# A change to a kernel

A Trainium2 kernel in Tile. Each change is traced through the code before it is run; then its result is given, and at the end why.

## The inputs

From the reference program:

~~~python
D_MODEL = 1024
BATCH = 1
SEQ = 512
DEPTH = 1
N_HEADS_A = 8
HEAD_DIM = 64
WIDTH_A = N_HEADS_A * HEAD_DIM
KV_RANK = 128
IDX_HEADS = 8
IDX_DIM = 64
TOPK_MAX = 256
N_HEADS_B = 8
WIDTH_B = N_HEADS_B * HEAD_DIM
BLOCK_Q = 128
N_BUCKETS = 32
MAX_EXACT = N_BUCKETS // 2
MAX_DISTANCE = 128
ATTN_SCALE = HEAD_DIM ** -0.5
IDX_SCALE = (IDX_HEADS ** -0.5) * (IDX_DIM ** -0.5)
N_GROUPS = 4
EXPERTS_PER_GROUP = 8
N_EXPERTS = N_GROUPS * EXPERTS_PER_GROUP
D_EXPERT = 256
TOP_K_INNER = 2
PLE_DIM = 256
EPS = 1e-6
_COLS = [
    ("q_a", WIDTH_A),
    ("c_kv", KV_RANK),
    ("q_idx", IDX_HEADS * IDX_DIM),
    ("k_idx", IDX_DIM),
    ("w_idx", IDX_HEADS),
    ("qkv_b", 3 * WIDTH_B),
    ("gate_a", D_MODEL),
    ("gate_b", D_MODEL),
]
IN_COLS = sum(c for _, c in _COLS)
DEPTH_2 = 2
GRID_W = 64
CTX_LEN = 256
N_MIXERS = 3
ROPE_BASE = 10000.0
Q_BLOCK = 128
N_MOD = 6
MLA_HEADS = 8
MLA_NOPE = 128
MLA_ROPE = 64
MLA_V = 128
MLA_Q_RANK = 384
MLA_KV_RANK = 256
def setup_inputs(seed=0):
    out = dict(first_inputs(seed))
    for name, value in second_inputs(seed + 1).items():
        if name != "x":
            out[name + "_2"] = value
    return out
def setup_inputs(seed=0):
    import zlib
    import numpy as np
    out = dict(_drawn_inputs(seed))
    spreads = {}
    factors = {'kv_norm': 2.857,
     'b_r1': 8.0,
     'b_r2': 6.365,
     'ple_norm': 5.958,
     'ctx_2': 3.842,
     'norm1_w_2': 6.856,
     'norm2_w_2': 6.493,
     'mla_q_norm_w_2': 8.0,
     'mla_kv_norm_w_2': 8.0,
     'mla_qn_w_2': 8.0,
     'mla_qr_w_2': 8.0,
     'mla_kn_w_2': 8.0,
     'mla_kr_w_2': 8.0,
     'hg_o_norm_w_2': 8.0}
    for name, (base, spread) in spreads.items():
        noise = np.random.default_rng([zlib.crc32(name.encode()), seed]).standard_normal(out[name].shape)
        drawn = base * np.exp(spread * noise) if base else spread * noise
        out[name] = jnp.asarray(drawn.astype(out[name].dtype))
    for name, factor in factors.items():
        out[name] = (out[name] * factor).astype(out[name].dtype)
    return out
~~~

## The kernel

This version passes the check below. Parts that the changes do not touch are left out, as marked.

~~~python
import math
from contextlib import ExitStack
import numpy as np
import concourse.bass as bass
import concourse.tile as tile
from concourse import mybir
F32 = mybir.dt.float32
F32R = mybir.dt.float32r
BF = mybir.dt.bfloat16
I32 = mybir.dt.int32
U32 = mybir.dt.uint32
AF = mybir.ActivationFunctionType
# ... lines 13 to 17 left out
S = 512
SC = 256
NT = S + SC
# ... lines 21 to 87 left out
def open_wp(k, raw=3, side="left"):
    k.RB = raw
    k.wp_pool = k.pool(name="wp", bufs=1, side=side)
# ... lines 91 to 150 left out
def lin(k, wh, wl, kc, xh, xl, outs, first=True, last=True):
    nc = k.nc
    for c in range(kc):
        for ps, sl in outs:
            nc.tensor.matmul(ps, wh[:, c], xh[:, c, sl], start=first and c == 0, stop=False)
            nc.tensor.matmul(ps, wh[:, c], xl[:, c, sl], start=False, stop=False)
        for ps, sl in outs:
            nc.tensor.matmul(ps, wl[:, c], xh[:, c, sl], start=False, stop=last and c == kc - 1)
def rsqrt(k, pool, out, src, scale):
    m = pool.tile([128, 16], F32, name="rsm", tag="rsm")[:, :out.shape[-1]]
    k.nc.vector.tensor_scalar(m, src, scale, EPS, op0=ALU.mult, op1=ALU.add)
    return rsqrt_of(k, pool, out, m)
def rsqrt_of(k, pool, out, m):
    nc = k.nc
    t = pool.tile([128, 16], F32, name="rst", tag="rst")[:, :out.shape[-1]]
    nc.scalar.activation(t, m, AF.Ln)
    nc.scalar.activation(out, t, AF.Exp, scale=-0.5)
    nc.vector.tensor_mul(out=t, in0=out, in1=out)
    nc.vector.tensor_mul(out=t, in0=t, in1=m)
    nc.vector.tensor_scalar(t, t, -0.5, 1.5, op0=ALU.mult, op1=ALU.add)
    return nc.vector.tensor_mul(out=out, in0=out, in1=t)
def rstd_sum(k, pool, x, kc, n, tag="", bufs=2):
    ss = pool.tile([128, n], F32, name="ss" + tag, tag="ss")
    for c in range(kc):
        add_square(k, pool, ss, x[:, c], c == 0, tag=tag, bufs=bufs)
    return ss
def add_square(k, pool, ss, x, first, scale=1.0, tag="", bufs=2, eng=None):
    nc = k.nc
    eng = eng or nc.vector
    if first:
        nc.scalar.activation(ss, x, AF.Square, scale=scale)
    else:
        sq = pool.tile([128, x.shape[-1]], F32, name="sq" + tag, tag="sq", bufs=bufs)
        nc.scalar.activation(sq, x, AF.Square, scale=scale)
        eng.tensor_tensor(out=ss, in0=ss, in1=sq, op=ALU.add)
def rstd_bcast(k, pool, psp, x, kc, n, width, tag=""):
    nc = k.nc
    nt = n // 128
    ss = rstd_sum(k, pool, x, kc, n, tag)
    pt = psp.tile([128, 512], F32, name="pst" + tag, tag="b")
    for t in range(nt):
        nc.tensor.matmul(pt[:, 2 * t:2 * t + 2], ss[:, t * 128:(t + 1) * 128], k.ones[:, :2], start=True, stop=True)
    r = pool.tile([128, 16], F32, name="r" + tag, tag="r")
    rsqrt(k, pool, r[:, :2 * nt], pt[:, :2 * nt], 1.0 / width)
    return [bcast(k, psp, r[:, 2 * t0:], min(nt - t0, 4)) for t0 in range(0, nt, 4)]
def bcast(k, psp, r, nt):
    pb = psp.tile([128, 512], F32, name="psb", tag="b")
    for t in range(nt):
        k.nc.tensor.matmul(pb[:, t * 128:(t + 1) * 128], r[:, 2 * t:2 * t + 1].to_broadcast([128, 128]),
                           cst(k, "ident"), start=True, stop=True)
    return pb[:, :nt * 128]
def split_to(k, hi, lo, src):
    nc = k.nc
    nc.scalar.copy(out=hi, in_=src)
    nc.vector.tensor_sub(out=lo, in0=src, in1=hi.bitcast(F32))
def norm_gain(k, pool, psp, x, n, gname, hi, lo, keep=None, tag=""):
    nc = k.nc
    pbs = rstd_bcast(k, pool, psp, x, 8, n, float(D), tag)
    for c in range(8):
        t = keep[:, c] if keep is not None else pool.tile([128, n], F32, name="nt" + tag, tag="nt")
        o = 0
        for pb in pbs:
            w = pb.shape[-1]
            nc.vector.scalar_tensor_tensor(t[:, o:o + w], x[:, c, o:o + w], vec(k, gname, c), pb,
                                           op0=ALU.mult, op1=ALU.mult)
            o += w
        if hi is not None:
            split_to(k, hi[:, c], lo[:, c], t)
def attention(k, x):
    nc, tc, I = k.nc, k.tc, k.I
    full = slice(0, S)
    with k.pool(name="gt", bufs=1, side="right") as gp:
        GT = gp.tile([128, 16, S], F32, name="GT")
        with k.pool(name="at", bufs=1) as ap, k.pool(name="adr", bufs=1, space=DRAM) as dr:
            st = attn_proj(k, x, ap, dr, GT)
            op = k.pool(name="ao", bufs=1, side="right")
            ot = op.__enter__()
            oa, ob = ot.tile([128, 4, S], F32, name="oa"), ot.tile([128, 4, S], F32, name="ob")
            last = attn_heads(k, st, oa, ob)
        with ExitStack() as es:
# ... lines 231 to 236 stand in the diff
                split_to(k, obH[:, j], obL[:, j], ob[:, j])
            with tc.issue_after(last[0].ins), tc.issue_after(last[1].ins):
                for m in range(8):
                    nc.scalar.activation(GT[:, 2 * m:2 * m + 2], GT[:, 2 * m:2 * m + 2], AF.Sigmoid)
                log_exp_table(k)
            gs = wstream(k, I["wbr"], range(16), 4)
            for m in range(8):
                for i, (oH, oL) in enumerate(((oaH, oaL), (obH, obL))):
                    _, wh, wl = next(gs)
                    py = pp.tile([128, S], F32, name="py")
                    lin(k, wh, wl, 4, oH, oL, [(py, full)])
                    nc.vector.tensor_mul(out=GT[:, 2 * m + i], in0=py, in1=GT[:, 2 * m + i])
# ... lines 249 to 255 stand in the diff
                    cs = slice(c, c + 4)
                    lin(k, wh[:, cs], wl[:, cs], 4, mH[:, cs], mL[:, cs], [(po, full)], c == 0, c == 4)
                    if c == 0 and m:
                        k.router.add(x, m - 1)
                nc.vector.tensor_add(out=x[:, m], in0=po, in1=x[:, m])
            k.router.add(x, 7)
        op.__exit__(None, None, None)
class Router:
    SQ = 144
    def __init__(self, k, pool):
# ... lines 266 to 280 stand in the diff
        for t in range(4):
            ts = slice(t * 128, (t + 1) * 128)
            nc.tensor.matmul(self.pr[:, t * 36:t * 36 + 36], x[:, c, ts], self.w[:, c], start=c + t == 0, stop=False,
                             skip_group_check=True)
        for t in range(4) if c > 5 else ():
            ts = slice(t * 128, (t + 1) * 128)
            self.last = nc.tensor.matmul(self.pr[:, self.SQ + 2 * t:self.SQ + 2 * t + 2], self.ss[:, ts],
                                         self.k.ones[:, :2], start=False, stop=c + t == 10, skip_group_check=True)
class Banks:
    def __init__(self, ps, tag, bufs):
        self.ps, self.tag, self.bufs = ps, tag, bufs
    def tile(self, shape, dt, name, tag=None):
        return self.ps.tile([128, 512], F32, name="bk_" + self.tag, tag=self.tag, bufs=self.bufs)
def attn_proj(k, x, ap, dr, GT):
    nc, tc, I = k.nc, k.tc, k.I
    full = slice(0, S)
    T = lambda name, *sh: ap.tile([128, *sh], F32, name=name)
    ckvT, qaT, qbT, kbT, vb = T("ckvT", S), T("qaT", 4, S), T("qbT", 4, S), T("kbT", 4, S), T("vb", 4, 512)
    cn, wuk, wuv, wi = T("cn", 4, 128), T("wuk", 4, 128), T("wuv", 8, 64), T("wi", 4, 8)
    acc = [None] + [T(f"acc{t}", (t + 1) * 128) for t in range(1, 4)]
    scr = dr.tile([128, 8, 640], F32, name="scr")
    with ExitStack() as es:
        Q = lambda name, bufs=1, **kw: es.enter_context(k.pool(name=name, bufs=bufs, **kw))
        hp, ps = Q("hp"), Q("aps", space=PSUM)
        mm = Banks(ps, "mm", 3)
        bank = lambda: ps.tile([128, 512], F32, name="ps_w", tag="w", bufs=2)
        hH, hL = hp.tile([128, 8, S], F32R, name="hH"), hp.tile([128, 8, S], F32R, name="hL")
        kiT, qiT = hp.tile([128, S], F32, name="kiT"), hp.tile([128, 4, S], F32, name="qiT")
        with k.pool(name="np", bufs=2) as wk, k.pool(name="tp", bufs=2) as tp:
            rb = tp.tile([32, 8], F32, name="rb", bufs=1)
            nc.gpsimd.dma_start(out=rb, in_=I["rel_bias"])
            t5 = tp.tile([32, 640], F32, name="t5", bufs=1)
            nc.gpsimd.dma_start(out=t5, in_=I["t5"])
            for h in range(8):
                fb = tp.tile([128, 640], F32, name="fb")
                for o, w in ((0, 320), (320, 320)):
                    pb = bank()
                    nc.tensor.matmul(pb[:, :w], rb[:, h:h + 1].to_broadcast([32, 128]), t5[:, o:o + w],
                                     start=True, stop=True)
                    nc.vector.tensor_copy(out=fb[:, o:o + w], in_=pb[:, :w])
                nc.gpsimd.dma_start(out=scr[:, h], in_=fb)
            nc.gpsimd.dma_start(out=wuk, in_=I["wuk"])
            nc.gpsimd.dma_start(out=wuv, in_=I["wuv"])
            norm_gain(k, wk, mm, x, S, "attn_norm", hH, hL)
            ws = wstream(k, I["win"], range(35), 8)
            def proj(n):
                for _ in range(n):
                    m, wh, wl = next(ws)
                    p = mm.tile(None, None, None)
                    lin(k, wh, wl, 8, hH, hL, [(p, full)])
                    if m == 0:
                        wiT = wk.tile([8, S], F32, name="wiT", tag="sq")
                        nc.scalar.activation(wiT, p[:8], AF.Copy, scale=IDX_SCALE)
                        pw = bank()
                        for t in range(4):
                            nc.tensor.transpose(pw[:, t * 8:t * 8 + 8], wiT[:, t * 128:(t + 1) * 128],
                                                cst(k, "ident")[:8, :8])
                        nc.vector.tensor_copy(out=wi, in_=pw[:, :32].rearrange("p (a b) -> p a b", a=4))
                    elif m == 1:
                        nc.scalar.copy(out=kiT, in_=p)
                    elif m < 6:
                        nc.scalar.copy(out=qiT[:, m - 2], in_=p)
                    elif m == 6:
                        raw = wk.tile([128, 1, S], F32, name="craw", tag="sq")
                        nc.scalar.copy(out=raw[:, 0], in_=p)
                        pb, = rstd_bcast(k, wk, mm, raw, 1, S, 128.0, "c")
                        nc.vector.scalar_tensor_tensor(ckvT, raw[:, 0], vec(k, "kv_norm"), pb,
                                                       op0=ALU.mult, op1=ALU.mult)
                    elif m < 11:
                        nc.scalar.activation(qaT[:, m - 7], p, AF.Copy, scale=0.125)
                    elif m < 15:
                        nc.scalar.activation(qbT[:, m - 11], p, AF.Copy, scale=0.125)
                    elif m < 19:
                        nc.scalar.copy(out=kbT[:, m - 15], in_=p)
                    else:
                        nc.scalar.copy(out=GT[:, m - 19], in_=p)
            proj(6)
            for t in range(3, 0, -1):
                n = (t + 1) * 128
                for h in range(8):
# ... lines 361 to 373 left out
                for _ in range(16):
# ... lines 375 to 382 left out
            for half in range(2):
                pv = [bank(), bank()]
                raw = [k.wp.tile([128, k.RN], F32, tag="raw", name="raw", bufs=k.RB) for _ in range(2)]
# ... lines 386 to 401 left out
def attn_heads(k, st, oa, ob):
    nc, tc, I = k.nc, k.tc, k.I
# ... lines 404 to 407 left out
    with k.pool(name="awk", bufs=2) as wk, k.pool(name="ahp", bufs=1, space=PSUM) as ps:
# ... lines 409 to 443 left out
            nc.vector.reciprocal(sm, sm)
            for t in range(3, -1, -1):
                o = slice(TO[t], TO[t] + (t + 1) * 128)
                nc.gpsimd.tensor_scalar(lg[:, o], lg[:, o], sm[:, t:t + 1], 1.0, op0=ALU.mult, op1=ALU.mult)
            return lg, last
        def dsa2(h, lg, _):
            r0 = 64 * (h % 2)
            pT = wk.tile([128, W], F32, name="pT", bufs=1)
            for js in ((0,), (1, 3), (2,)):
                pt = bank()
                for j in js:
                    o = JO[j] - JO[js[0]]
                    for t in range(j, 4):
                        nc.tensor.transpose(pt[:, o + (t - j) * 128:o + (t - j + 1) * 128],
                                            lg[:, TO[t] + j * 128:TO[t] + (j + 1) * 128], ident)
                n = sum(512 - 128 * j for j in js)
                nc.vector.tensor_copy(out=pT[:, JO[js[0]]:JO[js[0]] + n], in_=pt[:, :n])
            px = bank()
            for j in range(4):
                nc.tensor.matmul(px[:, j * 128:], cn[:, j], pT[:, JO[j]:JO[j] + 512 - 128 * j], start=j == 0, stop=j == 3)
            oT = wk.tile([128, S], F32, name="oT", bufs=1)
            nc.scalar.copy(out=oT, in_=px)
            nc.tensor.matmul(px[r0:r0 + 64], wuv[:, h], oT, start=True, stop=True)
            nc.vector.tensor_copy(out=oa[r0:r0 + 64, h // 2], in_=px[r0:r0 + 64])
        BK = ((0, 512), (512, 512), (1024, 256))
        two = lambda a, o, d: bass.AP(tensor=a.tensor, offset=a[:, o:o + 1].offset, ap=[list(a.ap[0]), [d, 2], [1, 128]])
        zat = lambda pz, j, o, n: pz[(0, 1, 2, 1)[j]][:, JO[j] % 512 + o:JO[j] % 512 + o + n]
        def sb1(h):
            r0 = 64 * (h % 2)
            pz = []
            ab = wk.tile([128, W], F32, name="ab")
            sp = wk.tile([128, W], F32, name="sp")
            for (o, n), js in zip(BK, ((0,), (1, 3), (2,))):
                p = ps.tile([128, 512], F32, name="ps_z", tag="z", bufs=4)
                pz.append(p)
                for j in js:
                    nc.tensor.matmul(p[:, JO[j] - o:JO[j] - o + 512 - 128 * j],
                                     kbT[r0:r0 + 64, h // 2, j * 128:(j + 1) * 128], qbT[r0:r0 + 64, h // 2, j * 128:],
                                     start=j < 3, stop=True, skip_group_check=j == 3)
                nc.scalar.activation(ab[:, o:o + n], p[:, :n], AF.Abs)
            nc.scalar.activation(ab, ab, AF.Exp, scale=-1.0)
            nc.scalar.activation(ab, ab, AF.Ln, bias=1.0)
            for (o, n), p in zip(BK, pz):
                nc.vector.scalar_tensor_tensor(sp[:, o:o + n], p[:, :n], 0.0, ab[:, o:o + n], op0=ALU.max, op1=ALU.add)
            for o, d in ((0, 512), (896, 128)):
                nc.gpsimd.tensor_tensor(out=two(sp, o, d), in0=two(sp, o, d),
                                        in1=cst(k, "sbmask")[:, None, :].to_broadcast([128, 2, 128]), op=ALU.mult)
            return pz, sp
        def sb2(h, po, pz, sp):
            r0 = 64 * (h % 2)
            for j in range(3, -1, -1):
                for jj in range(3, j - 1, -1):
                    n = 512 - 128 * jj
                    nc.tensor.matmul(zat(pz, j, (jj - j) * 128, n), cst(k, "tri") if jj == j else k.nones,
                                     sp[:, JO[jj]:JO[jj] + n], start=False, stop=jj == j, skip_group_check=True)
            at = wk.tile([128, W], F32, name="at", tag="ab")
            neg = cst(k, "sbneg")
            for (o, n), p, d in zip(BK, pz, (None, 384, None)):
                if d is None:
                    nc.vector.tensor_add(out=p[:, :128], in0=p[:, :128], in1=neg)
                else:
                    nc.vector.tensor_add(out=two(p, 0, d), in0=two(p, 0, d),
                                         in1=neg[:, None, :].to_broadcast([128, 2, 128]))
                last = nc.scalar.activation(at[:, o:o + n], p[:, :n], AF.Exp)
            for j in range(3, -1, -1):
                nc.tensor.matmul(po[r0:r0 + 64, j * 128:], vb[:, j, h * 64:h * 64 + 64],
                                 at[:, JO[j]:JO[j] + 512 - 128 * j], start=j == 3, stop=j == 0, skip_group_check=True)
            return last
        d, s = [dsa1(0), dsa1(1)], sb1(0)
        for h in range(8):
            dsa2(h, *d[h])
            if h < 6:
                d.append(dsa1(h + 2))
            s_next = sb1(h + 1) if h < 7 else None
            if h % 2 == 0:
                po = ps.tile([128, 512], F32, name="ps_o", tag="o", bufs=1)
            last = sb2(h, po, *s)
            if h % 2:
                nc.scalar.copy(out=ob[:, h // 2], in_=po)
            s = s_next
# ... lines 524 to 529 stand in the diff
    ident = cst(k, "ident")
# ... lines 531 to 539 stand in the diff
        bank = lambda tag, bufs: ps.tile([128, 512], F32, name="mps_" + tag, tag=tag, bufs=bufs)
# ... lines 541 to 555 stand in the diff
        tokF, wS, rS = slot[:, 0], slot[:, 1], slot[:, 2]
        with k.pool(name="mr", bufs=1) as rp:
            f2 = lambda name, *sh: rp.tile([128, *sh], F32, name=name)
            hnt = [rp.tile([128, D], F32, name="hnt", bufs=4) for t in range(4)]
            nc.gpsimd.dma_start(out=br, in_=I["br"].partition_broadcast(128))
            nc.gpsimd.dma_start(out=iota, in_=I["iota"].partition_broadcast(128))
            rsqrt(k, rp, r, pr[:, Router.SQ:Router.SQ + 8], 1.0 / D)
            lg = f2("lg", 4, 36)
            for t in range(4):
                V.scalar_tensor_tensor(lg[:, t], pr[:, t * 36:t * 36 + 36], r[:, 2 * t:2 * t + 1], br,
                                       op0=ALU.mult, op1=ALU.add)
            bc = lambda a, n: a[:, :, None].to_broadcast([128, 4, n])
            row = lambda a, n: a[:, None, :].to_broadcast([128, 4, n])
            g4, e32 = lg[:, :, 0:4], lg[:, :, 4:36].rearrange("p t (g i) -> p t g i", g=4)
            def first_max(v, n, rank, name):
                mx, eq, fr, oh = f2(name + "m", 4), f2(name + "e", 4, n), f2(name + "f", 4), f2(name + "o", 4, n)
                V.reduce_max(mx, v, axis=AX.X)
                V.tensor_tensor(out=eq, in0=v, in1=bc(mx, n), op=ALU.is_equal)
                V.tensor_mul(out=eq, in0=eq, in1=row(rank, n))
                V.reduce_max(fr, eq, axis=AX.X)
                V.tensor_tensor(out=oh, in0=eq, in1=bc(fr, n), op=ALU.is_equal)
                return mx, oh
            gm, goh = first_max(g4, 4, cst(k, "rank4"), "g")
            ge = f2("ge", 4, 4)
            V.tensor_sub(out=ge, in0=g4, in1=bc(gm, 4))
            exp = nc.scalar.activation(ge, ge, AF.Exp)
            for t in range(4):
                h = hnt[t]
                for q in range(2):
                    pt = bank("t", 2)
                    for c in range(4):
                        with tc.issue_after(k.router.last.ins):
                            nc.tensor.transpose(pt[:, c * 128:(c + 1) * 128], x[:, 4 * q + c, t * 128:(t + 1) * 128],
                                                ident)
                    with tc.issue_after(exp.ins) if t > 1 else ExitStack():
                        nc.scalar.copy(out=h[:, q * 512:(q + 1) * 512], in_=pt)
                nc.sync.dma_start(out=hn[t * 128:(t + 1) * 128], in_=h)
            em = f2("em", 4, 4, 8)
            V.tensor_mul(out=em, in0=e32, in1=goh[:, :, :, None].to_broadcast([128, 4, 4, 8]))
            e8 = f2("e8", 4, 8)
            V.reduce_sum(e8, em.rearrange("p t g i -> p t i g"), axis=AX.X)
            v1, o1 = first_max(e8, 8, cst(k, "rank8"), "p")
            e8b = f2("e8b", 4, 8)
            V.scalar_tensor_tensor(e8b, o1, -3e38, e8, op0=ALU.mult, op1=ALU.add)
            v2, o2 = first_max(e8b, 8, cst(k, "rank8"), "q")
            A = f2("A", 2, 4, 32)
            for i, o in enumerate((o1, o2)):
                V.tensor_mul(out=A[:, i].rearrange("p t (g i) -> p t g i", g=4),
                             in0=goh[:, :, :, None].to_broadcast([128, 4, 4, 8]),
                             in1=o[:, :, None, :].to_broadcast([128, 4, 4, 8]))
            At = rp.tile([128, 4, 32], BF, name="At")
            V.tensor_add(out=At, in0=A[:, 0], in1=A[:, 1])
            pp = bank("t", 2)
            for t in range(4):
                for v in range(t + 1):
                    nc.tensor.matmul(pp[:, t * 32:t * 32 + 32], k.strib if v == t else k.onesb, At[:, v],
                                     start=v == 0, stop=v == t)
            Ai, w2 = f2("Ai", 2, 4, 2, 32), f2("w2", 2, 4, 2)
            At_, R = [rp.tile([128, 2, 4, w], F32R, name=n) for n, w in (("At_", 32), ("R", 128))]
            for i in range(2):
                V.tensor_mul(out=At_[:, i], in0=A[:, i], in1=cst(k, "tokid")[:, :, None].to_broadcast([128, 4, 32]))
            pos, tmp, pr_ = f2("pos", 4, 32), f2("tmp", 2, 4, 32), f2("pr_", 2, 4)
            V.tensor_copy(out=pos, in_=pp[:, :128].rearrange("p (a b) -> p a b", a=4))
            V.tensor_mul(out=tmp, in0=A, in1=pos[:, None].to_broadcast([128, 2, 4, 32]))
            V.reduce_sum(pr_, tmp, axis=AX.X)
            pk = bank("t", 2)
            for i in range(2):
                V.tensor_tensor(out=R[:, i].rearrange("p t (a b) -> p t a b", a=2),
                                in0=iota[:, None, None, :64].to_broadcast([128, 4, 2, 64]),
                                in1=pr_[:, i, :, None, None].to_broadcast([128, 4, 2, 64]), op=ALU.is_equal)
                for t in range(4):
                    nc.tensor.matmul(pk[:, :32], R[:, i, t], At_[:, i, t], start=i + t == 0, stop=i + t == 4)
            for j in range(2):
                V.tensor_copy(out=tokS[64 * j:64 * j + 64], in_=pk[64 * j:64 * j + 64, j:32:2])
            pg, ex, den = f2("pg", 4), f2("ex", 4), f2("den", 4)
            V.tensor_sub(out=ex, in0=v2, in1=v1)
            nc.scalar.activation(ex, ex, AF.Exp)
            V.reduce_sum(pg, ge, axis=AX.X)
            V.reciprocal(pg, pg)
            V.tensor_scalar(den, ex, 1.0, None, op0=ALU.add)
            V.reciprocal(den, den)
            V.tensor_mul(out=w2[:, 0, :, 0], in0=den, in1=pg)
            V.tensor_mul(out=w2[:, 1, :, 0], in0=w2[:, 0, :, 0], in1=ex)
            for i in range(2):
                nc.gpsimd.tensor_copy(out=w2[:, i, :, 1], in_=r[:, 0:8:2])
            pw = bank("t", 2)
            for i in range(2):
                V.tensor_mul(out=Ai[:, i], in0=A[:, i, :, None].to_broadcast([128, 4, 2, 32]),
                             in1=w2[:, i, :, :, None].to_broadcast([128, 4, 2, 32]))
                for t in range(4):
                    nc.tensor.matmul(pw[:, :64], R[:, i, t].bitcast(F32),
                                     Ai[:, i, t].rearrange("p a b -> p (a b)"), start=i + t == 0, stop=i + t == 4)
            ov, nov = f2("ov", 2, 4), f2("nov", 1)
            V.tensor_scalar(ov, pr_, float(CAP), None, op0=ALU.is_ge)
            V.reduce_sum(nov, ov, axis=AX.XY)
            pn = bank("t", 2)
            nc.tensor.matmul(pn[:, :1], k.ones, nov, start=True, stop=True)
            V.tensor_copy(out=novi, in_=pn[:, :1])
            pw = pw[:, :64].rearrange("p (a b) -> p a b", a=2)
            for j in range(2):
                h = slice(64 * j, 64 * j + 64)
                V.tensor_copy(out=slot[h, 0], in_=pk[h, j:32:2])
                V.tensor_copy(out=slot[h, 1:], in_=pw[h, :, j:32:2])
            wo = f2("wo", 2, 4)
            V.tensor_mul(out=wo, in0=w2[:, :, :, 0], in1=ov)
            for t in range(4):
                V.tensor_scalar(rest[:, t], A[:, 0, t], wo[:, 0, t:t + 1], None, op0=ALU.mult)
                V.scalar_tensor_tensor(rest[:, t], A[:, 1, t], wo[:, 1, t:t + 1], rest[:, t],
                                       op0=ALU.mult, op1=ALU.add)
        gp = P("mhg", 2)
        def gather(p):
            hg = gp.tile([128, D], F32, name="hg")
            d = nc.gpsimd.indirect_dma_start(out=hg, out_offset=None, in_=hn,
                                             in_offset=bass.IndirectOffsetOnAxis(ap=tokS[:, p:p + 1], axis=0))
# ... lines 670 to 676 stand in the diff
        def combine(yh, yl, at):
            for c in range(8):
                pc = bank("c", 2)
                nc.tensor.matmul(pc, yh[:, c * 128:(c + 1) * 128], at, start=True, stop=False)
                nc.tensor.matmul(pc, yl[:, c * 128:(c + 1) * 128], at, start=False, stop=True)
                V.tensor_add(out=x[:, c], in0=pc, in1=x[:, c])
        late = None
        for p in range(NE // 2):
            hg, _ = got[p] if p < 2 else gather(p)
            hT = sp.tile([128, 8, 128], F32, name="hT")
            for q in range(2):
                pt = bank("t", 2)
                for c in range(4):
                    nc.tensor.transpose(pt[:, c * 128:(c + 1) * 128], hg[:, (4 * q + c) * 128:(4 * q + c + 1) * 128],
                                        ident)
                V.tensor_mul(out=hT[:, 4 * q:4 * q + 4], in0=pt.rearrange("p (a b) -> p a b", a=4), in1=gain(q, 128))
            if p == 10:
                with tc.issue_after(silu.ins):
                    context(k, cp, bank, mod, cx)
            wg = [ahead[e] if e < len(ahead) else weights(e) for e in (2 * p, 2 * p + 1)]
            pu = bank("u", 1)
            for c in range(8):
                for j in range(2):
                    nc.tensor.matmul(pu[64 * j:64 * j + 64], hT[:, c, 64 * j:64 * j + 64], wg[j][0][:, c],
                                     start=c == 0, stop=c == 7)
            sg = sp.tile([128, 256], F32, name="sg")
            silu = nc.scalar.activation(sg, pu[:, :256], AF.Silu, scale=rS[:, p:p + 1])
            V.scalar_tensor_tensor(sg, pu[:, 256:], rS[:, p:p + 1], sg, op0=ALU.mult, op1=ALU.mult)
            if late:
                combine(*late)
            pt = bank("t", 2)
            for f_ in range(2):
                nc.tensor.transpose(pt[:, f_ * 128:(f_ + 1) * 128], sg[:, f_ * 128:(f_ + 1) * 128], ident)
            hd = sp.tile([128, 2, 128], F32, name="hd")
            V.tensor_copy(out=hd.rearrange("p a b -> p (a b)"), in_=pt[:, :256])
            yh, yl, at = [sp.tile([128, w_], F32R, name=n, tag=n + str(p % 2), bufs=1)
                          for n, w_ in (("yh", D), ("yl", D), ("at", S))]
            V.tensor_scalar(at, iota, tokF[:, p:p + 1], None, op0=ALU.is_equal)
            for q in range(2):
                py = bank("y", 2)
                for f_ in range(2):
                    for j in range(2):
                        nc.tensor.matmul(py[64 * j:64 * j + 64], hd[:, f_, 64 * j:64 * j + 64],
                                         wg[j][1][:, f_, q * 512:(q + 1) * 512], start=f_ == 0, stop=f_ == 1)
                h, l = yh[:, q * 512:(q + 1) * 512], yl[:, q * 512:(q + 1) * 512]
                nc.scalar.activation(h, py, AF.Copy, scale=wS[:, p:p + 1])
                V.scalar_tensor_tensor(l, py, wS[:, p:p + 1], h.bitcast(F32), op0=ALU.mult, op1=ALU.subtract)
            late = yh, yl, at
        combine(*late)
        k.silu = silu
class Stats:
    def __init__(self, k, pool, n, fast=False):
        self.k, self.pool, self.n, self.fast = k, pool, n, fast
        self.ss = pool.tile([128, n], F32, name=f"ss{n}")
        self.rb = pool.tile([128, n], F32, name=f"rb{n}")
        self.i, self.bank, self.pt = 0, None, None
    def add(self, x):
        i, self.i = self.i, (self.i + 1) % 8
        nc = self.k.nc
        sq = self.ss if i == 0 else self.pool.tile([128, S], F32, name="sqs", bufs=5 if self.fast else 2)[:, :self.n]
        self.last = nc.scalar.activation(sq, x, AF.Square)
        if i == 0:
            self.parts = [sq]
        elif i == 7 or i == 4 and self.fast:
            self.parts.append(sq)
        else:
            eng = nc.vector if i > 4 and self.fast else nc.gpsimd
            eng.tensor_tensor(out=self.parts[-1], in0=self.parts[-1], in1=sq, op=ALU.add)
        if self.bank and (i == 6 or i == 3 and self.fast):
            self.sums()
    def sums(self):
        nt, start, stop = self.n // 128, self.pt is None, self.i == 0 and len(self.parts) == 1
        if start:
            self.pt = self.tile()
        p = self.parts.pop(0)
        for t in range(nt):
            self.k.nc.tensor.matmul(self.pt[:, 2 * t:2 * t + 2], p[:, t * 128:(t + 1) * 128],
                                    self.k.ones[:, :2], start=start and t == 0, stop=stop and t == nt - 1)
    def finish(self, bank=None):
        k, nt = self.k, self.n // 128
# ... lines 757 to 763 left out
    def tile(self, *a, **kw):
        return self.bank()
# ... lines 766 to 777 left out
def context(k, pool, bank, mod, cx):
    nc = k.nc
    class B:
        def tile(self, *a, **kw):
            return bank("t", 2)
    nt = SC // 128
    ss = pool.tile([128, SC], F32, name="ssc")
    for j in range(8):
# ... lines 786 to 791 left out
        nc.scalar.activation(c if j else ss, c, AF.Square)
        if j:
            nc.gpsimd.tensor_tensor(out=ss, in0=ss, in1=c, op=ALU.add)
    split_to(k, cx.hi[:, :, SC:], cx.lo[:, :, SC:], mod[:, 0:8])
    pt = bank("t", 2)
    for t in range(nt):
        nc.tensor.matmul(pt[:, 2 * t:2 * t + 2], ss[:, t * 128:(t + 1) * 128], k.ones[:, :2],
# ... lines 799 to 803 left out
    nc, tc, I = k.nc, k.tc, k.I
# ... lines 805 to 850 left out
def ctx_products(k, cx, raw, rp, ps):
# ... lines 852 to 854 left out
    ss, sq, bias = raw[:, 6].rearrange("p (a b) -> p a b", a=3), raw[:, 7, :SC], raw[:, 7, SC:SC + 12]
    bias = bias.rearrange("p (a b) -> p a b", a=6)
    for m, p in mla_in(k, B, cx.hi, cx.lo):
# ... lines 858 to 860 left out
        for i, (o, n) in enumerate(GROUPS):
            if m == o:
                A.activation(ss[:, i], raw[:, m, CX], AF.Square)
            elif o < m < o + n:
                A.activation(sq, raw[:, m, CX], AF.Square)
                nc.gpsimd.tensor_tensor(out=ss[:, i], in0=ss[:, i], in1=sq, op=ALU.add)
    cx.r, mr = rp.tile([128, 16], F32, name="rcx"), rp.tile([128, 16], F32, name="mcx")
    pt = B.tile(None, None, None)
    for i, (o, n) in enumerate(GROUPS):
        for t in range(2):
            nc.tensor.matmul(pt[:, 4 * i + 2 * t:4 * i + 2 * t + 2], ss[:, i, t * 128:(t + 1) * 128], k.ones[:, :2],
# ... lines 872 to 878 left out
def ple(k, x, cx, mod, raw, rp, ps, Q):
    nc, tc, I = k.nc, k.tc, k.I
# ... lines 881 to 884 left out
    ap, wk, ep = Q("pla"), Q("plw", 2), Q("ple")
# ... lines 886 to 897 left out
    with k.pool(name="plh", bufs=1) as hp:
# ... lines 899 to 904 left out
        for m, wh, wl in wstream(k, I["wplg"], range(8), 8):
            pg, pq = mm.tile(None, None, None), mm.tile(None, None, None)
            lin(k, wh, wl, 8, hH, hL, [(pg, full)])
            _, wh, wl = next(ps_)
# ... lines 909 to 936 left out
def ada(k, bank, pool, layer):
    nc = k.nc
    mod = k.cp.tile([128, 48, 2], F32, name=f"mod{layer}")
    for g in range(12):
# ... lines 941 to 955 left out
        if g // 2 in (1, 4):
            gain = vec(k, ("n1", "n2")[g // 8] + f"_{layer}", 4 * (g % 2), 4)
# ... lines 958 to 974 left out
def ple_mla(k, x, cx, mod):
    nc, tc, I = k.nc, k.tc, k.I
    with ExitStack() as es:
        P = lambda name, bufs=1, **kw: es.enter_context(k.pool(name=name, bufs=bufs, **kw))
        rp = P("mlr", side="right")
# ... lines 980 to 982 left out
        lp = k.pool(name="mlc", bufs=1, side="right")
        with ExitStack() as e2:
            Q = lambda name, bufs=1, **kw: e2.enter_context(k.pool(name=name, bufs=bufs, **kw))
            ps = Q("mlp", space=PSUM, side="right")
# ... lines 987 to 1001 left out
        def prepared():
            lp.__exit__(None, None, None)
            o.append(P("mlo", side="right").tile([128, 2, 4, NT], F32R, name="o1"))
# ... lines 1005 to 1013 left out
        pp = P("mlq", 2, space=PSUM, side="right")
# ... lines 1015 to 1020 left out
        for (m, wh, wl), (_, parts) in zip(wstream(k, I["mwo"], [m for m, _ in order], 8), order):
# ... lines 1022 to 1045 left out
    nc, tc, I = k.nc, k.tc, k.I
# ... lines 1047 to 1083 left out
def mla_heads(k, lat, ps, hp_, wk, adp, out, prepared):
    nc, tc, I = k.nc, k.tc, k.I
# ... lines 1086 to 1091 left out
    def pair(hp):
# ... lines 1093 to 1098 left out
        T = lambda name, *sh: [hp_.tile([128, *sh], F32R, name=name + n) for n in "HL"]
        return qw, kw, T("qn", 2, NT), T("kn", 2, NT), hp_.tile([128, 2, NT], F32R, name="qr"), \
            hp_.tile([128, 6, 256], F32, name="vn")
    def prep1(pr, t, after=None):
# ... lines 1103 to 1184 left out
    def att2(pr, hp, i, t, st):
        vn = pr[5]
        _, sc, p, nk = st
# ... lines 1188 to 1202 left out
    for t in range(6):
        st.append(prep1(prs[0], t))
# ... lines 1205 to 1212 left out
    at = (0, 1, 3, 5, 7, 9)
    for hp in range(4):
        if hp < 3:
            prs.append(pair(hp + 1))
        for u, (i, t) in enumerate(units):
# ... lines 1218 to 1220 left out
            late.append((prs[hp], hp, i, t, s))
# ... lines 1222 to 1236 left out
def ffn(k, x, c, mod, w13, w2):
    nc, tc, I = k.nc, k.tc, k.I
# ... lines 1239 to 1241 left out
    with ExitStack() as es:
        P = lambda name, bufs=1, **kw: es.enter_context(k.pool(name=name, bufs=bufs, **kw))
        fp, pp = P("ffp"), P("ffq", 1, space=PSUM)
# ... lines 1245 to 1249 left out
        for half in range(2):
            g13 = wstream(k, w13, range(22 * half, 22 * half + 22), 8)
            for f in range(11):
                pg = []
                for tag in ("g", "u"):
                    with ExitStack() as e2:
                        for ins in k.stx.last if half == f == 0 and c is None else ():
                            e2.enter_context(tc.issue_after(ins.ins))
                        _, wh, wl = next(g13)
                    pg.append((wh, wl, [(bank(tag), full)] + ([(bank(tag + "c")[:, :SC], CX)] if c is not None else [])))
                if half == f == 0:
# ... lines 1261 to 1266 left out
                    wk = P("ffw", 2)
# ... lines 1268 to 1275 left out
                for (g, sl), (u, _) in zip(pg[0][2], pg[1][2]):
# ... lines 1277 to 1312 left out
def hgrn(k, x, c, mod):
    nc, tc, I = k.nc, k.tc, k.I
    V = nc.vector
    with ExitStack() as es:
        P = lambda name, bufs=1, **kw: es.enter_context(k.pool(name=name, bufs=bufs, **kw))
        op = P("hgo", side="right")
        oT = op.tile([128, 8, S], F32, name="oT")
        ap = P("hgv", side="right")
# ... lines 1321 to 1325 left out
        pp = P("hgp", 6, space=PSUM, side="right")
        k.stx.bank = lambda: pp.tile([128, 512], F32, name="st", bufs=2)
        pl = []
        for h in (6, 7):
# ... lines 1330 to 1335 left out
            for m in range(4 if h == 6 else 8):
                if m >= len(pl):
                    pl.append(pp.tile([128, 512], F32, name="pl"))
# ... lines 1339 to 1345 left out
def hgrn_heads(k, x, c, mod, Q, lb, oml, oT, ap):
    nc, tc, I = k.nc, k.tc, k.I
# ... lines 1348 to 1350 left out
    pa_ = k.pool(name="hga", bufs=1, side="right")
    p_ = pa_.__enter__()
    aH, aL = [p_.tile([128, 8, NT], F32R, name="a" + n) for n in "HL"]
    with k.pool(name="hgt", bufs=1, side="right") as np_, k.pool(name="hgq", bufs=1, space=PSUM) as pp:
# ... lines 1355 to 1390 left out
    wk = Q("hgk", 1)
    ws = wstream(k, I["hgw"], range(32), 8)
    T = lambda name, *sh, bufs=1: wk.tile([128, *sh], F32, name=name, bufs=bufs)
# ... lines 1394 to 1397 left out
    def gates(h):
        q, G = T("q", S, bufs=2), T("G", S, bufs=2)
        KK, EE, SG, TT = T("KK", 2, NT, bufs=2), T("EE", 2, NT, bufs=2), T("SG", 2, NT + 1), T("TT", 2, 6, bufs=2)
        _, wh, wl = next(ws)
# ... lines 1402 to 1404 left out
        _, wh, wl = next(ws)
# ... lines 1406 to 1410 left out
        for d in range(2):
            _, wh, wl = next(ws)
# ... lines 1413 to 1416 left out
            lt.append(pl)
# ... lines 1418 to 1449 left out
    def scan(h, q, G, KK, EE, TT, fill=None):
# ... lines 1451 to 1527 left out
        sq = T("sq", S)
        A.activation(sq, po, AF.Square)
        pn = bank("a", 3)
        nc.tensor.matmul(pn, k.ones, sq, start=True, stop=True)
        A.activation(sq, pn, AF.Ln, bias=k.eps, scale=1.0 / 128)
        A.activation(sq, sq, AF.Exp, scale=-0.5)
        V.scalar_tensor_tensor(oT[:, h], po, vec(k, "onorm"), sq, op0=ALU.mult, op1=ALU.mult)
        G_.tensor_tensor(out=oT[:, h], in0=oT[:, h], in1=G, op=ALU.mult)
    g, fill = gates(0), None
    for h in range(8):
        n = gates(h + 1) if h < 7 else None
        if h == 6:
            pa_.__exit__(None, None, None)
            pa_ = k.pool(name="hgx", bufs=1, side="right")
# ... lines 1542 to 1546 left out
    for _ in fill:
        pass
    return *late, lambda: pa_.__exit__(None, None, None)
def program(tc, I, out):
    nc = tc.nc
    k = K()
    with ExitStack() as es:
# ... lines 1554 to 1563 left out
        open_wp(k, 2, "right")
# ... lines 1565 to 1573 left out
def prep(inp):
# ... lines 1575 to 1589 left out
    A["wr"] = rows_P(np.concatenate([g["w_r1"][0], g["w_r2"][0].transpose(1, 0, 2).reshape(D, 32)], 1))
# ... lines 1591 to 1639 left out
    k.nc, k.tc, k.I = nc, tc, I
# ... lines 1641 to 1673 left out
    I = {n: nc.dram_tensor("in_" + n, a.shape, mybir.dt.from_np(a.dtype), kind="ExternalInput").ap()
         for n, a in arrays.items()}
# ... lines 1676 to 1681 left out
~~~

## The check

Each version is built for the chip and then run in the instruction-level simulator with its race detector on. The run must end, and the outputs must be finite and agree with the reference within bounds. A version can fail by a data race, a semaphore race, a deadlock, NaN or inf, wrong values, a read of memory that it has not written, or a refusal by the build. The simulator fills memory that was never written with NaN and refuses most reads of bytes that still belong to an earlier tile. Tile gives a tile its slot at its first write; tiles of one tag take their slots in the order in which the code first writes them, while other ready work may be reordered; a deadlock over slots is found when the kernel is built.

## Change 1, to the kernel above

~~~diff
--- before.py
+++ after.py
@@ -231,6 +231,7 @@
             Q = lambda name, bufs=1, **kw: es.enter_context(k.pool(name=name, bufs=bufs, **kw))
             mp, wk, pp = Q("mp"), Q("mwk", 3), Q("mpp", 3, space=PSUM)
             mH, mL = mp.tile([128, 8, S], F32R, name="mH"), mp.tile([128, 8, S], F32R, name="mL")
+            k.router = Router(k, mp)
             oaH, oaL, obH, obL = [mp.tile([128, 4, S], F32R, name=n) for n in ("oaH", "oaL", "obH", "obL")]
             for j in range(4):
                 split_to(k, oaH[:, j], oaL[:, j], oa[:, j])
@@ -249,7 +250,6 @@
                 mt = wk.tile([128, S], F32, name="mt")
                 nc.gpsimd.tensor_tensor(out=mt, in0=GT[:, 2 * m], in1=GT[:, 2 * m + 1], op=ALU.add)
                 split_to(k, mH[:, m], mL[:, m], mt)
-            k.router = Router(k, wk)
             for m, wh, wl in wstream(k, I["wout"], range(8), 8):
                 po = pp.tile([128, S], F32, name="po")
                 for c in (0, 4):
@@ -266,15 +266,16 @@
         self.k, self.pool = k, pool
         self.ps = k.pool(name="mpr", bufs=1, space=PSUM, side="right")
         self.pr = self.ps.__enter__().tile([128, 512], F32, name="pr")
-        self.w = pool.tile([128, 8, 36], F32, name="wr", bufs=1)
+        self.w = pool.tile([128, 8, 36], F32, name="wr")
+        self.sq = [pool.tile([128, S], F32, name="sqr") for _ in range(4)]
         k.nc.gpsimd.dma_start(out=self.w, in_=k.I["wr"])
         k.nc.gpsimd.tensor_tensor(out=self.w, in0=self.w, in1=vec(k, "ffn_norm", 0, 8)[:, :, None].to_broadcast(
             [128, 8, 36]), op=ALU.mult)
     def add(self, x, c):
         nc = self.k.nc
-        sq = self.pool.tile([128, S], F32, name="sqr", bufs=2)
+        sq = self.sq[c % 2]
         if c in (0, 7):
-            self.ss = sq = self.pool.tile([128, S], F32, name="ssr", bufs=2)
+            self.ss = sq = self.sq[2 + c % 2]
         nc.scalar.activation(sq, x[:, c], AF.Square)
         if sq is not self.ss:
             nc.gpsimd.tensor_tensor(out=self.ss, in0=self.ss, in1=sq, op=ALU.add)
@@ -524,6 +525,7 @@
     return d[7][1], last
 NE = 32
 CAP = 64
+PLACE = [1, 0, 2, 3, 4, 1, 0] + [3, 2, 1, 4] + [3, 0, 2, 1, 4] * 4 + [3]
 def moe(k, x, mod, cx):
     nc, tc, I = k.nc, k.tc, k.I
     V = nc.vector
@@ -531,9 +533,7 @@
     with ExitStack() as es:
         P = lambda name, bufs=1, **kw: es.enter_context(k.pool(name=name, bufs=bufs, **kw))
         mp = P("mo")
-        wps = [None] * 5
-        for i in (4, 2, 3, 0, 1):
-            wps[i] = P("mw%d" % i, side="right")
+        wps = [P("mw%d" % i, side="right") for i in range(5)]
         pr = k.router.pr
         es.push(k.router.ps)
         ps = P("mps", 1, space=PSUM)
@@ -541,15 +541,13 @@
         f = lambda name, *sh: mp.tile([128, *sh], F32, name=name)
         hn = k.dram.tile([S, D], F32, name="hn")
         def weights(e, q=nc.sync):
-            p = wps[e % 5]
+            p = wps[PLACE[e]]
             a = p.tile([128, 8, 512], F32, name="wgu")
             q.dma_start(out=a, in_=I["wgu"][e])
             b = p.tile([128, 2, D], F32, name="wdn")
             k.moe_end = q.dma_start(out=b, in_=I["wdn"][e])
             return a, b
-        ahead = [None] * 5
-        for e in (0, 2, 4, 1):
-            ahead[e] = weights(e)
+        ahead = [weights(e) for e in range(4)]
         r, br = f("r", 8), f("br", 36)
         rest, novi, iota = f("rest", 4, 32), mp.tile([128, 1], I32, name="novi"), f("iota", S)
         tokS, slot = mp.tile([128, NE // 2], I32, name="tokS"), f("slot", 3, NE // 2)
@@ -670,7 +668,7 @@
             return hg, d
         got = [gather(0), gather(1)]
         with tc.issue_after(got[1][1].ins):
-            ahead[3] = weights(3, nc.gpsimd)
+            ahead.append(weights(4, nc.gpsimd))
         moe_rest(k, x, hn, r, rest, novi, bank)
         sp, cp = P("msp", 2), P("mcx")
         gain = lambda q, n: vec(k, "ffn_norm", 4 * q, 4)[:, :, None].to_broadcast([128, 4, n])
~~~

### Trace

1. The diff by hunk.
 - attention: `k.router = Router(k, mp)` moves ahead of the splits. Its pool changes from `wk` (bufs 3) to `mp` (bufs 1). The old call before the `wout` loop goes.
 - Router.__init__: `wr` loses `bufs=1`. A list `self.sq` of four `[128, S]` F32 tiles, all named `sqr`, is made.
 - Router.add: the tiles `sqr` and `ssr` (bufs 2 each) become `self.sq[c % 2]` and `self.sq[2 + c % 2]`.
 - New constant `PLACE`.
 - moe: the five weight pools `mw0`..`mw4` open in order 0..4.
 - moe: `weights` uses `wps[PLACE[e]]`, and `ahead` holds experts 0..3, loaded on the sync queue.
 - moe: expert 4, not 3, is appended on the gpsimd queue after the second gather.

2. The moved Router call. `self.ps` is entered on the PSUM right side after `mpp`, which is opened on the line above, as it was before. `pr` is one bank, and PSUM pool order is unchanged. The `wr` DMA and the `tensor_tensor` scaling by `ffn_norm` are issued earlier, on gpsimd over SBUF operands. The first reader of `self.w` is the matmul in `add(x, 0)`, later in code, so Tile's RAW tracking orders it. `mp` stays open until the `ExitStack` exits, after `k.router.add(x, 7)`. This closes.

3. The `wr` tile without `bufs`. `mp` comes from `Q("mp")`, whose lambda has `bufs=1`, so `wr` has one slot, as before. It is allocated once. This closes.

4. How many slots does `self.sq` have? The line is `self.sq = [pool.tile([128, S], F32, name="sqr") for _ in range(4)]`. No `tag` and no `bufs` is given. Tiles without an explicit tag share by name. The same file gives a contrast: `hnt = [rp.tile([128, D], F32, name="hnt", bufs=4) for t in range(4)]` asks for `bufs=4` in a bufs-1 pool in order to have four live tiles under one name. Likewise `oaH, oaL, obH, obL` get distinct names in this same `mp`. So the four `sqr` tiles are four tiles of one tag with a single 2048-byte slot per partition.

5. Lifetimes by hand.
 - c = 0: `self.ss = sq = self.sq[2]`. `nc.scalar.activation(sq, x[:, 0], AF.Square)` is the first write of tile 2, which takes the only slot. `sq is self.ss`, so there is no add.
 - c = 1: `sq = self.sq[1]`. The activation is the first write of tile 1 and needs the slot. Then `nc.gpsimd.tensor_tensor(out=self.ss, in0=self.ss, in1=sq, op=ALU.add)` reads and writes tile 2 and reads tile 1.
 - c = 2: `self.sq[0]`, the same pattern with tile 2.
 - c = 3, 5: `self.sq[1]` again; c = 4, 6: `self.sq[0]` again; every one adds into tile 2.
 - c = 6: matmuls under `for t in range(4) if c > 5 else ()` read `self.ss` = tile 2.
 - c = 7: `self.ss = self.sq[3]`, a fourth tile, read by its own matmuls.

6. Can the slot pass from tile 2 to tile 1 in time? A release depends on all accessors of the tile. The last accessors of tile 2 are the c = 6 matmuls, and before them the gpsimd adds at c = 1..6. The c = 1 add needs tile 1 written; writing tile 1 needs the slot; the slot needs tile 2 released; the release needs the c = 1 add. That is a cycle.

7. Could reordering break it? Tiles of one tag are first written in code order, so tile 2 goes first, then 1, 0 and 3. Even in another order, the c = 1 add needs tiles 1 and 2 alive together, which one slot cannot hold. Tiles 0 and 1 also overlap, since `self.sq[1]` is written at c = 1, 3 and 5 and `self.sq[0]` at c = 2, 4 and 6. No order serves. The old code kept `sqr` and `ssr` as separate names with `bufs=2` each, so ss and sq never competed.

8. Is the pool possibly of more bufs? The line `mp, wk, pp = Q("mp"), Q("mwk", 3), Q("mpp", 3, space=PSUM)` gives `mp` the default 1. `k.pool` itself is in left-out lines, but the explicit `bufs=4` on `hnt` in `P("mr", bufs=1)`-style pools agrees with sharing by name.

9. PLACE. Lengths are 7 + 4 + 20 + 1 = 32 = `NE`. Experts 0..4 get 1, 0, 2, 3, 4, all distinct. The pairs used together are (0,1): 1,0; (2,3): 2,3; (4,5): 4,1; (6,7): 0,3; (8,9): 2,1; (10,11): 4,3; (12,13): 0,2; (14,15): 1,4; (16,17): 3,0; the last, (30,31): 4,3. From index 11 the sequence is 3,0,2,1,4 with period 5, so e = 30 is index 19 of that run, giving 4. No pair shares a pool, so no in-pair wait exists. Expert 5 takes pool 1 after expert 0, used in pair 0. This closes.

10. `ahead`. The list has four entries before `append`, then five, with index 4 equal to expert 4. `ahead[e] if e < len(ahead)` runs after the append, so expert 3 is `ahead[3]` and expert 4 is `ahead[4]`. Indexing is right. Pools are opened 0..4 on the right stack and exited by the same `ExitStack` in reverse, so the stack discipline holds. Reused bytes of earlier pools are ordered by Tile's dependencies.

11. Weighing. The moe hunks close. The riskiest access, the first write of `self.sq[1]` at c = 1, has no line that frees its slot: the single `sqr` slot is held by the accumulator until after c = 6. The cycle arises on every schedule, and a deadlock over slots is found at the build. The forecast is a deadlock in building the attention output stage.

Verdict before the run: it deadlocks (chance of passing: 4 in 100).

### Result

The version deadlocked.

~~~text
DeadlockException: Deadlock detected!
Tile wgu_4781 (needed by I-4782, InstDMACopy from kernel.py::546) is waiting for a slot of tag 'wgu' (without tag= or offset=, a tile's tag is its name) of pool 'mw1' (bufs=1); all of that tag's slots are held by wgu_3977.
Tile wdn_4783 (needed by I-4784, InstDMACopy from kernel.py::548) is waiting for a slot of tag 'wdn' (without tag= or offset=, a tile's tag is its name) of pool 'mw1' (bufs=1); all of that tag's slots are held by wdn_3979.
Tile wgu_4877 (needed by I-4878, InstDMACopy from kernel.py::546) is waiting for a slot of tag 'wgu' (without tag= or offset=, a tile's tag is its name) of pool 'mw0' (bufs=1); all of that tag's slots are held by wgu_3981.
Tile wdn_4879 (needed by I-4880, InstDMACopy from kernel.py::548) is waiting for a slot of tag 'wdn' (without tag= or offset=, a tile's tag is its name) of pool 'mw0' (bufs=1); all of that tag's slots are held by wdn_3983.
Tile wgu_4977 (needed by I-4978, InstDMACopy from kernel.py::546) is waiting for a slot of tag 'wgu' (without tag= or offset=, a tile's tag is its name) of pool 'mw2' (bufs=1); all of that tag's slots are held by wgu_3985.
Tile wdn_4979 (needed by I-4980, InstDMACopy from kernel.py::548) is waiting for a slot of tag 'wdn' (without tag= or offset=, a tile's tag is its name) of pool 'mw2' (bufs=1); all of that tag's slots are held by wdn_3987.
Tile sqr_2728 (needed by I-3186, InstActivation from kernel.py::279) is waiting for a slot of tag 'sqr' (without tag= or offset=, a tile's tag is its name) of pool 'mp' (bufs=1); all of that tag's slots are held by sqr_2729.
If the tiles on a line above must be live at the same time, raise bufs= for their tag or give some of them another tag.
  line 1675, in kernel: with tile.TileContext(nc, schedule_with_timeline_sim=True) as tc:
~~~

## Trying a fix

Step 6 already found it: `sqr_2728`, needed by I-3186, is `self.sq[1]` at c = 1, and its holder `sqr_2729` is `self.sq[2]`, the accumulator. The `wgu` and `wdn` lines name later experts queued behind this stall. Tag `sqr` of `mp` needs four slots.

~~~diff
--- before.py
+++ after.py
@@ -268,5 +268,5 @@
         self.pr = self.ps.__enter__().tile([128, 512], F32, name="pr")
         self.w = pool.tile([128, 8, 36], F32, name="wr")
-        self.sq = [pool.tile([128, S], F32, name="sqr") for _ in range(4)]
+        self.sq = [pool.tile([128, S], F32, name="sqr", bufs=4) for _ in range(4)]
         k.nc.gpsimd.dma_start(out=self.w, in_=k.I["wr"])
         k.nc.gpsimd.tensor_tensor(out=self.w, in0=self.w, in1=vec(k, "ffn_norm", 0, 8)[:, :, None].to_broadcast(
~~~

Four slots hold all four tiles, so no first write waits for the accumulator. They take 8 KiB per partition in `mp`, the amount that `sqr` and `ssr` with two slots each took in `wk`, open over the same span. Every reuse in `PLACE` follows an earlier pair. The remaining risk is that the first deadlock hid one among the reordered weight pools, whose bytes may overlap attention's pools; the equal space total makes passing likely. Chance of passing: 88 in 100.

The patched version passed the check.

The pass confirms that four slots suffice and that no second deadlock was hidden; the patched version was not run on a chip. The try's sentence that the tag "needs four slots" asks for more than the lifetimes in step 5 do. At most three of the tiles must be live together, `self.sq[2]`, `self.sq[1]` and `self.sq[0]`. `self.sq[3]` is first written at c = 7 and can take the slot of `self.sq[1]`, whose last use is the add at c = 5. By that reading three slots would also do, though no run tested it. It cures the fault, gives up nothing of the change and leaves its hunks in place, though no run tested one of them alone. The try's reading of the `wgu` and `wdn` lines as queued behind the stall was an inference, which the pass bears out.

## Why change 1 failed

The message states the deciding rule: without `tag=` or `offset=`, a tile's tag is its name. A tag has as many slots as its pool's bufs unless the tile sets its own, so making a list of tiles adds no slot. Before the change, `sqr` and `ssr` were separate tags with `bufs=2` each, so accumulator and square never competed.

On a chip. The build stops while the instructions are being ordered, so no program exists and nothing reaches a chip.

The trace in hindsight. The forecast was right, and by the right cause; steps 4 to 6 decided it.

Step 2 slips twice without effect: `mpp` is opened two lines above the moved call, not on the line above, and the first reader of `self.w` is the scaling `tensor_tensor` in `Router.__init__`, not the matmul in `add(x, 0)`.

Step 8 rested partly on left-out lines of `k.pool`; the message settles it with `pool 'mp' (bufs=1)`. The patched version keeps the moved router, `PLACE` and the reordered loads, so the closings of steps 3, 9 and 10, and that of step 2 apart from its slips, agree with the check.

To carry over. When per-call tiles become a list of tiles made once under one name, count how many are live together, and compare that with the bufs of the pool they now come from, or with their own `bufs=` where they set one, since an untagged tile's tag is its name.
